# A change to a kernel

A Trainium2 kernel in Tile. Each change is traced through the code before it is run; then its result is given, and at the end why.

## The inputs

From the reference program:

~~~python
D_MODEL = 1024
BATCH = 1
SEQ = 1024
DEPTH = 1
MEM_LEN = 256
NORM_EPS = 1e-6
HALF_STEP = 0.5
D_FF = 2816
RWKV_HEADS = 8
RWKV_HEAD_DIM = 64
RWKV_WIDTH = RWKV_HEADS * RWKV_HEAD_DIM
DECAY_LORA = 64
AAA_LORA = 64
GATE_LORA = 128
RWKV_GN_EPS = 64e-5
RWKV_SIZES = (RWKV_WIDTH, RWKV_WIDTH, RWKV_WIDTH, DECAY_LORA, AAA_LORA, GATE_LORA)
RWKV_COLS = 3 * RWKV_WIDTH + DECAY_LORA + AAA_LORA + GATE_LORA
SWA_Q_HEADS = 8
SWA_KV_HEADS = 2
SWA_GROUP = SWA_Q_HEADS // SWA_KV_HEADS
SWA_HEAD_DIM = 64
SWA_SIZES = (SWA_Q_HEADS * SWA_HEAD_DIM, SWA_KV_HEADS * SWA_HEAD_DIM, SWA_KV_HEADS * SWA_HEAD_DIM)
SWA_COLS = SWA_Q_HEADS * SWA_HEAD_DIM + 2 * SWA_KV_HEADS * SWA_HEAD_DIM
WINDOW = 128
BLOCK = 128
ROPE_THETA = 500000.0
ROPE_DIM = SWA_HEAD_DIM // 4
MEM_HEADS = 4
MEM_HEAD_DIM = 128
MEM_WIDTH = MEM_HEADS * MEM_HEAD_DIM
N_BRANCH = 3
BRANCH_WIDTH = 512
IN_SIZES = (RWKV_COLS, SWA_COLS, MEM_WIDTH, N_BRANCH * D_MODEL)
NEG_INF = -1e30
~~~

The reference program's inputs, by name, type and shape:

~~~text
x: float32 [1, 1024, 1024]
mem: float32 [1, 256, 1024]
positions: int32 [1, 1024]
ffn1_pre_g: float32 [1, 1024]
ffn1_w_in: float32 [1, 1024, 5632]
ffn1_w_out: float32 [1, 2816, 1024]
ffn1_post_g: float32 [1, 1024]
mix_pre_g: float32 [1, 1024]
w_in: float32 [1, 1024, 6144]
gate_b: float32 [1, 3072]
rwkv_mu: float32 [1, 1792]
rwkv_w0: float32 [1, 512]
rwkv_w_up: float32 [1, 64, 512]
rwkv_a0: float32 [1, 512]
rwkv_a_up: float32 [1, 64, 512]
rwkv_g_up: float32 [1, 128, 512]
rwkv_k_k: float32 [1, 512]
rwkv_k_a: float32 [1, 512]
rwkv_r_k: float32 [1, 8, 64]
rwkv_gn_g: float32 [1, 512]
rwkv_gn_b: float32 [1, 512]
swa_sinks: float32 [1, 8]
mem_norm_g: float32 [1, 1024]
mem_w_kv: float32 [1, 1024, 1024]
w_branch: float32 [1, 3, 512, 1024]
w_out: float32 [1, 1024, 1024]
mix_post_g: float32 [1, 1024]
ffn2_pre_g: float32 [1, 1024]
ffn2_w_in: float32 [1, 1024, 5632]
ffn2_w_out: float32 [1, 2816, 1024]
ffn2_post_g: float32 [1, 1024]
~~~

## The kernel

This version passes the check below. Parts that the changes do not touch are left out, as marked.

~~~python
import contextlib
import numpy as np
import concourse.bacc as bacc
import concourse.bass as bass
import concourse.tile as tile
from concourse import mybir
from concourse.bass_utils import run_bass_kernel_spmd
F32 = mybir.dt.float32
F32R = mybir.dt.float32r
I32 = mybir.dt.int32
ALU = mybir.AluOpType
ACT = mybir.ActivationFunctionType
AXX = mybir.AxisListType.X
P = 128
T = 1024
TH = 512
D = 1024
KD = D // P
DFF = 2816
KF = DFF // P
MEM = 256
EPS = 1e-6
KO = KF // 2
OUT_PHASES = {"ffn1": ("a11", "s1", "s2", "s3", "s4", "a22", "a12"), "ffn2": ("a11", "s1", "s2", "s4", "s3", "a12", "a22")}
OUT_FACTOR = {"a11": "b11", "s1": "t1", "s2": "t2", "s4": "b22", "s3": "t3", "a12": "b21", "a22": "t4"}
FACTORS = ("b11", "t1", "t2", "b22", "t3", "b21", "t4")
# ... lines 27 to 34 stand in the diff
TAIL = ((0, 0, TH // 2), (0, TH // 2, TH))
NPAIR = 4
MAIN_PSUM = ("po", "px", "py", "pr", "pgate", "pq", "pb", "pw")
OPS = 8
KEEP = KO - OPS
RAWS = 4
KH = KD // 2
BRANCHES = (0, 2, 1)
# ... lines 43 to 48 stand in the diff
NC_ = T // C
DECAY = float(np.exp(-0.5))
GN_EPS = 64e-5
THETA = 500000.0
def _two_pi_parts():
    rest, parts = 2.0 * np.pi, []
    for _ in range(2):
        parts.append(float(np.ldexp(np.floor(np.ldexp(rest, 8 + 11 * len(parts))), -8 - 11 * len(parts))))
        rest -= parts[-1]
    return parts + [float(np.float32(rest))]
TWO_PI_PARTS = _two_pi_parts()
VECS = [
    ("ffn1_pre_g", 8), ("ffn1_post_g", 8), ("mix_pre_g", 8), ("mix_post_g", 8),
# ... lines 62 to 66 left out
_o = 0
for _n, _c in VECS:
    VOFF[_n] = (_o, _c)
    _o += _c
NVEC = _o
class Builder:
    def __init__(self, nc, tc, io):
        self.nc, self.tc, self.io = nc, tc, io
# ... lines 75 to 85 stand in the diff
                seq += items
                first = [("win", f) for f in MIX_FIRST]
# ... lines 88 to 95 stand in the diff
                seq += items
        self.seq = seq
        self.raws = []
# ... lines 99 to 106 stand in the diff
            elif kind == "out":
                self.raws += [(self.io[name][i[1]][:, b], "out" if n else None) for n, b in enumerate(OUT_BLOCKS[i[0]])]
            else:
                self.raws += [(self.io[name][i][:, q], None) for q in halves]
        self.raw_pos, self.raw_ready = 0, []
        self.stage = self.stage_pool = self.out_raws = None
        self.raw_then = {}
        self.lead, self.urgent = 300, 1000
# ... lines 115 to 118 left out
        pool, tag, bufs = {None: (self.wpool, "w_raw", RAWS), "in": (self.stage_pool, "t", 8), "out": (self.stage_pool, "w_raw2", self.out_raws)}[stage]
        return pool.tile([P, TH], F32, tag=tag, name="w_raw", bufs=bufs).rearrange("p (k c) -> p k c", c=P)
    def raw(self):
        used = self.raw_pos - len(self.raw_ready)
        while self.raw_pos < min(used + RAWS, len(self.raws)):
# ... lines 124 to 128 left out
            self.raw_ready.append(t)
            self.raw_pos += 1
            self.raw_then.get(self.raw_pos, lambda: None)()
        return self.raw_ready.pop(0)
    def operand(self, x, engine=None, pool=None):
        bufs = KEEP if pool else OPS
        pool = pool or self.wpool
        hi = pool.tile([P, 4, P], F32R, tag="w_hi", name="w_hi", bufs=bufs)
        self.nc.scalar.copy(hi, x)
        lo = pool.tile([P, 4, P], F32R, tag="w_lo", name="w_lo", bufs=bufs)
        (engine or self.nc.vector).tensor_tensor(lo, x, hi.bitcast(F32), ALU.subtract)
        return hi, lo
    def operands(self):
        V, G = self.nc.vector, self.nc.gpsimd
        for name, i in self.seq:
            kind = name.partition("_")[2]
            e1, e2 = V, G if name in ("mkv_k", "mkv_v") else V
            if kind == "out":
                yield (name, i), self.out_operand(name, *i)
                continue
            a1 = self.raw()
            if kind in ("lower", "upper"):
                yield (name, i), self.operand(a1)
                continue
            if kind != "rest":
                yield (name, i), self.operand(a1, e1)
            a2 = self.raw()
            if kind != "rest":
                yield (name, i), self.operand(a2, e2)
            if kind in ("rest", "pair"):
# ... lines 159 to 170 left out
        V = self.nc.vector
# ... lines 172 to 191 left out
    def prefetch(self):
        with self.tc.high_priority(offset=self.lead):
            while self.op_pos < self.op_base + OPS:
                o = next(self.gen, None)
                if o is None:
                    return
                self.ops_ready.append(o)
                self.op_pos += 1
    def take(self, name, i, hold=False):
        if not hold:
            self.op_base = self.op_use
        self.prefetch()
        key, op = self.ops_ready.pop(0)
        assert key == (name, i), (key, name, i)
        self.op_use += 1
        return op
# ... lines 208 to 216 left out
    def mm3(self, out, w, x, first, last, **kw):
# ... lines 218 to 221 left out
        mm(out, wl, xh, start=False, stop=last, **kw)
    def project(self, w, u, outs):
        for k in range(KD):
            for h, o in outs.items():
                self.mm3(o, self.block(w, k), u[k][h], k == 0, k == KD - 1)
    def product(self, ps, w, x, first=False, last=False):
        for k in range(KH):
            self.mm3(ps, tuple(t[:, k] for t in w), x[k], first and k == 0, last and k == KH - 1, skip_group_check=True)
    def psum(self, name="mm", tag=None):
        tag = tag or ("mm" if name in MAIN_PSUM else "bg")
        return self.pmm.tile([P, TH], F32, tag=tag, name=name, bufs=4)
    def rstd(self, sqs, width, pool, n=TH, columns=False, quick=False, between=None, tag=None):
        nc = self.nc
        V = nc.vector
        nb = n // P
        ps = self.psum("ps_ms", tag)
        for j in range(nb):
            for i, sq in enumerate(sqs):
                mm = nc.tensor.matmul(ps[:, j : j + 1], sq[:, j * P : (j + 1) * P], self.ones, start=i == 0, stop=i == len(sqs) - 1)
                if between:
                    self.tc.keep_in_program_order(mm)
        m, y, hm, q = (pool.tile([P, 4], F32, tag="rs" + t, name="rs" + t, bufs=2)[:, :nb] for t in "myhq")
        with self.tc.high_priority(offset=self.lead):
            V.tensor_scalar(m, ps[:, :nb], 1.0 / width, EPS, ALU.mult, ALU.add)
            if quick:
                V.reciprocal(y, m)
                nc.scalar.activation(y, y, ACT.Sqrt)
            else:
                V.tensor_scalar(y.bitcast(I32), m.bitcast(I32), 1, None, ALU.logical_shift_right)
                V.tensor_scalar(y.bitcast(I32), y.bitcast(I32), -1, 0x5F3759DF, ALU.mult, ALU.add)
            V.tensor_scalar(hm, m, -0.5, None, ALU.mult)
            for _ in range(1 if quick else 3):
                V.tensor_tensor(q, y, y, ALU.mult)
                V.tensor_tensor(q, q, hm, ALU.mult)
                V.scalar_tensor_tensor(y, q, 1.5, y, ALU.add, ALU.mult)
        if between:
            between()
        out = self.psum("ps_rs", tag)
        with self.tc.high_priority(offset=self.lead):
            for j in range(nb):
                mm = nc.tensor.matmul(out[:, j * P : (j + 1) * P], y[:, j : j + 1].broadcast_to([P, P]), self.ident, start=True, stop=True)
                if between:
                    self.tc.keep_in_program_order(mm)
        return (out, y) if columns else out
# ... lines 266 to 272 stand in the diff
        for x in xs:
            sq = pool.tile([P, n], F32, tag=f"sq{n}", name="sq", bufs=3)
            nc.scalar.activation(sq, x, ACT.Square)
# ... lines 276 to 282 stand in the diff
        xs = [t[h][:, lo:hi] for t in x]
        rs = self.rstd([self.sum_squares(xs, pool)], D, pool, hi - lo, tag=tag)[:, : hi - lo]
        for k in range(KD):
            if lo == 0:
                u[k][h] = self.u_tile(), self.u_tile()
            t = pool.tile([P, TH], F32, tag="un", name="un", bufs=2)[:, : hi - lo]
            self.nc.vector.scalar_tensor_tensor(t, xs[k], self.vec(gname, k), rs, ALU.mult, ALU.mult)
            self.split(t, *(y[:, lo:hi] for y in u[k][h]))
    def u_tile(self, dtype=F32R):
        return self.upool.tile([P, TH], dtype, tag="u", name="u")
    def acc_tiles(self):
        out = self.new_u()
        for h in (0, 1):
            for k in range(KD):
                out[k][h] = self.qpool.tile([P, TH], F32, tag="acc", name="acc", bufs=16)
        return out
    def project_first(self, u, h, raws):
        for raw, f in zip(raws, MIX_FIRST):
# ... lines 301 to 311 stand in the diff
        self.fs = {"b11": [], "b21": []}
        for k in range(KD):
            if k < KH:
                hi, lo = self.u_tile(), self.u_tile()
            else:
                hi, lo = (self.qpool.tile([P, TH], F32R, tag="r2", name="r2", bufs=8) for _ in (0, 1))
            self.split(xs[k][0], hi, lo)
            self.fs["b11" if k < KH else "b21"].append((hi, lo))
    def factors_begin(self, pool):
# ... lines 321 to 327 stand in the diff
        V = self.nc.vector
        fs, t2, t3 = self.fs, self.t2, self.t3
        x11, x21, x12, x22 = self.quarters(xs)
        cut = lambda *ts: [t[:, part[1] : part[2]] for t in ts]
        for k in range(KH):
            V.tensor_tensor(*cut(t3[k], x22[k], x12[k]), ALU.subtract)
            V.tensor_tensor(*cut(t2[k], t3[k], x11[k]), ALU.add)
            self.split(*cut(t2[k], *fs["t2"][k]))
        for k in range(KH):
            t1 = pool.tile([P, TH], F32, tag="up" if k < 2 else "m1", name="t1", bufs=2)
            V.tensor_tensor(*cut(t1, x12[k], x11[k]), ALU.subtract)
            self.split(*cut(t1, *fs["t1"][k]))
    def factors_end(self, xs):
        V = self.nc.vector
        fs = self.fs
        x11, x21, x12, x22 = self.quarters(xs)
        quarter = lambda: self.qpool.tile([P, TH], F32R, tag="acc", name="f", bufs=16)
        for k in range(KH):
            V.tensor_tensor(self.t2[k], x21[k], self.t2[k], ALU.subtract)
        fs["t3"] = [(quarter(), quarter()) for _ in range(KH)]
        fs["t4"] = [(quarter(), quarter()) for _ in range(KH)]
        for x, n in ((self.t3, "t3"), (x22, "b22"), (self.t2, "t4")):
# ... lines 350 to 426 stand in the diff
        nc, fs = self.nc, self.fs
        V = nc.vector
        ahead = j < FIRST[f]
        name = f + ("_rest" if ahead else "_pair")
        if ahead:
            px = self.psum("px")
            m1 = pool.tile([P, TH], F32, tag="m1", name="m1", bufs=2)
            g0 = pool.tile([P, TH], F32, tag="gate", name="g", bufs=5)
            nc.sync.dma_start(m1, first_d[j, 0])
            nc.sync.dma_start(g0, first_d[j, 1])
        else:
            px, _, g0 = self.ffn_in_gate(name, j, pool)
        def out(ps, what):
            t = pool.tile([P, TH], F32, tag="px", name=what, bufs=3)
            with self.tc.high_priority(offset=self.lead):
                if ahead:
                    V.tensor_tensor(t, ps, m1, ALU.add)
                else:
                    nc.scalar.copy(t, ps)
            return t
        pz = self.psum("pz")
        self.product(px, self.take(name, j), fs["t2"], ahead)
        x = out(px, "u1")
        self.product(pz, self.take(name, j), fs["t1"], True)
        z = out(pz, "m5")
        self.product(px, self.take(name, j), fs["t3"])
        up = pool.tile([P, TH], F32, tag="up", name="up", bufs=2)
        with self.tc.high_priority(offset=self.lead):
            V.tensor_tensor(up, px, z, ALU.add)
        self.product(pz, self.take(name, j), fs["b22"], last=True)
        g1 = pool.tile([P, TH], F32, tag="gate", name="g", bufs=5)
        V.tensor_tensor(g1, pz, x, ALU.add)
        nc.scalar.activation(g1, g1, ACT.Silu)
# ... lines 460 to 462 left out
        if j % 2:
            store("b22", g1)
            p0, t3 = self.even
            V.tensor_tensor(t3, g1, t3, ALU.subtract)
            store("t3", t3)
            t2 = temp("h2")
            V.tensor_tensor(t2, t3, p0, ALU.add)
            store("t2", t2)
        self.product(px, self.take(name, j), fs["t4"], last=True)
        if ahead:
            V.tensor_tensor(m1, m1, px, ALU.add)
            V.tensor_tensor(g0, g0, m1, ALU.mult)
        else:
            V.tensor_tensor(g0, g0, px, ALU.mult)
        if j % 2:
            store("b21", g0)
# ... lines 479 to 496 left out
        with self.tc.high_priority(offset=self.lead):
# ... lines 498 to 503 left out
    def out_step(self, ps, w, x, first, last, cols=slice(0, TH), ms=range(4)):
        for m in ms:
            self.mm3(ps[m][:, cols], tuple(t[:, m] for t in w), tuple(t[:, cols] for t in x), first, last, skip_group_check=True)
    def out_evict(self, ph, ps, acc, cols=slice(0, TH)):
        o, h = {"a11": (0, 0), "a12": (0, 0), "s2": (0, 1), "s4": (0, 1), "s1": (4, 1), "s3": (4, 1), "a22": (4, 0)}[ph]
        for m in range(4):
            if h not in acc[o + m]:
                acc[o + m][h] = self.qpool.tile([P, TH], F32, tag="acc", name="acc", bufs=16)
# ... lines 512 to 521 left out
        kept, self.between = [], None
# ... lines 523 to 531 left out
        def steps(ph, a, b, part=None, keep=False):
# ... lines 533 to 577 left out
        self.between = lambda: steps("a22", 2, 5, a, True)
# ... lines 579 to 581 left out
        self.between = lambda: steps("a22", 3, 5, b, True)
        yield a, "all"
        self.between = None
# ... lines 585 to 587 left out
        h, lo, hi = part
# ... lines 589 to 596 left out
    def post_norm(self, acc, part, gcol, xr, pool, save=None, tag=None, sq=None, banks=()):
        nc = self.nc
        h, lo, hi = part
        cols = slice(h * TH + lo, h * TH + hi)
        xs = [acc[k][h][:, lo:hi] for k in range(KD)]
        end = save is self.io["out"]
        with self.tc.high_priority(offset=self.urgent if end else 0):
            sq = sq or self.sum_squares(xs, pool)
            for k in banks:
                x, xs[k] = xs[k], self.qpool.tile([P, TH], F32, tag="acc", name="acc", bufs=16)[:, lo:hi]
                nc.scalar.copy(xs[k], x)
        rs = self.rstd([sq], D, pool, hi - lo, quick=end, between=self.between if end else None, tag=tag)[:, : hi - lo]
# ... lines 609 to 617 left out
    def mixer_consts(self, cp):
        nc, io = self.nc, self.io
        V = nc.vector
# ... lines 621 to 665 left out
    def rwkv_block(self, f, u, out):
        nc = self.nc
        if self.first:
            raw = self.first.pop(0)
        else:
            raw = self.raw_tile()
# ... lines 672 to 675 left out
        cur, before = (self.chunked(raw[:, i : i + T], out) for i in (8, 7))
        nc.vector.tensor_tensor(out, before, cur, ALU.subtract)
        nc.vector.scalar_tensor_tensor(out, out, self.vec("rwkv_mu", f), cur, ALU.mult, ALU.add)
    def raw_tile(self):
        raw = self.rawpool.tile([P, T + 8], F32, tag="raw", name="raw", bufs=len(MIX_FIRST))
# ... lines 681 to 685 left out
    def rwkv_prep(self, u, pool, pk_d, ab_d, bonus_d):
        nc = self.nc
        V, S = nc.vector, nc.scalar
# ... lines 689 to 698 left out
        S.activation(self.sg, gd, ACT.Tanh, scale=0.5)
# ... lines 700 to 766 left out
        V = nc.vector
# ... lines 768 to 777 left out
    def rwkv_chain(self, pool, pk_d, inv_d, y):
        nc = self.nc
        V, S, G = nc.vector, nc.scalar, nc.gpsimd
        mm = nc.tensor.matmul
        sv = None
        lo, hi = slice(0, 64), slice(64, 128)
# ... lines 784 to 786 left out
        for c in range(NC_):
# ... lines 788 to 848 left out
            py = self.psum("y")
            outs = [(p, q, py[ROWS[q], p * C : (p + 1) * C]) for p in range(NPAIR) for q in (0, 1)]
# ... lines 851 to 854 left out
            S.copy(y[:, :, c * C : (c + 1) * C], v3(py))
            if c < NC_ - 1:
                sv = sv2
    def rwkv_finish(self, pool, y, bonus_d, ya_d):
        nc = self.nc
        V, S = nc.vector, nc.scalar
        rs = pool.tile([P, NPAIR, T], F32, name="yrs", bufs=1)
        halves = [(p, slice(h * TH, (h + 1) * TH)) for p in range(NPAIR) for h in (0, 1)]
        for p, cols in halves:
            sq = pool.tile([P, TH], F32, tag="fin", name="ysq", bufs=3)
            S.activation(sq, y[:, p, cols], ACT.Square)
            ps = self.psum("var")
            nc.tensor.matmul(ps, self.bones, sq, start=True, stop=True)
            S.activation(rs[:, p, cols], ps, ACT.Ln, bias=self.gn_eps, scale=1.0 / C)
        for p in range(NPAIR):
            S.activation(rs[:, p], rs[:, p], ACT.Exp, scale=-0.5)
        for p, cols in halves:
            bo = pool.tile([P, TH], F32, tag="fin", name="bo_in", bufs=3)
            nc.sync.dma_start(bo, bonus_d[p][:, cols])
            r = rs[:, p, cols]
            V.scalar_tensor_tensor(r, y[:, p, cols], self.vec("rwkv_gn_g", p), r, ALU.mult, ALU.mult)
            V.scalar_tensor_tensor(r, r, self.vec("rwkv_gn_b", p), bo, ALU.add, ALU.add)
            pg = self.psum("gup")
# ... lines 878 to 880 left out
    def gate_block(self, g, u, pool, gate_d):
        ps = {h: self.psum("pgate") for h in (0, 1)}
        self.project(self.strip("win", 24 + g), u, ps)
        self.gate_out(g, ps, pool, gate_d)
    def gate_out(self, g, ps, pool, gate_d):
        t = pool.tile([P, T], F32, tag="gate", name="gate", bufs=2)
        for h in (0, 1):
            self.nc.scalar.activation(t[:, h * TH : (h + 1) * TH], ps[h], ACT.Tanh, scale=0.5, bias=self.half_gb[:, g : g + 1])
        self.nc.sync.dma_start(gate_d[g], t)
    def gate_blocks_by_half(self, gs, u, pool, gate_d, between):
        ws = [self.strip("win", 24 + g, n > 0) for n, g in enumerate(gs)]
        ps = [{h: self.psum("pgate") for h in (0, 1)} for _ in gs]
        for h in (0, 1):
            for w, p in zip(ws, ps):
                self.project(w, u, {h: p[h]})
            if h == 0:
                out = between()
        for g, p in zip(gs, ps):
            self.gate_out(g, p, pool, gate_d)
        return out
    def memory_load(self, pool):
# ... lines 902 to 924 stand in the diff
            w = self.strip("mkv_k", h)
            ps = self.psum("pq")
            for k in range(KD):
                self.mm3(ps[:, :MEM], self.block(w, k), (hi[:, k], lo[:, k]), k == 0, k == KD - 1)
            t = pool.tile([P, MEM], F32, tag="km", name="km", bufs=2)
            V.tensor_tensor(t, ps[:, :MEM], rs, ALU.mult)
            nc.scalar.dma_start(km_d[:, h], t)
        pv = [self.psum("pq") for _ in (0, 1)]
        for s in range(4):
            w = [tuple(x.rearrange("p b c -> p (b c)") for x in op) for op in self.strip("mkv_v", s)]
            for a in (0, 1):
                k = 2 * s + a
                for i in (0, 1):
                    cols = slice(i * P, (i + 1) * P)
                    self.mm3(pv[i], (hi[:, k, cols], lo[:, k, cols]), w[a], k == 0, k == KD - 1)
        for i in (0, 1):
            t = pool.tile([P, 512], F32, tag="vm", name="vm", bufs=2)
            nc.scalar.activation(t, pv[i], ACT.Copy, scale=col[:, i : i + 1])
            nc.scalar.dma_start(vm_d[:, i], t)
    def rope_tables(self, pool, cos, sin):
        nc, io = self.nc, self.io
        V = nc.vector
        n = pool.tile([P, T], F32, name="turns", bufs=1)
        nc.scalar.dma_start(n.bitcast(I32), io["pos"].broadcast_to([P, T]))
# ... lines 949 to 952 left out
        V.tensor_scalar(n, ang, float(1.0 / (2.0 * np.pi)), magic, ALU.mult, ALU.add)
        V.tensor_scalar(n, n, magic, None, ALU.subtract)
        for c in TWO_PI_PARTS:
            V.scalar_tensor_tensor(ang, n, -c, ang, ALU.mult, ALU.add)
# ... lines 957 to 959 left out
        nc.scalar.activation(cos, n, ACT.Sin, scale=-1.0, bias=self.half_pi)
        V.tensor_scalar(sin, sin, self.rope_c[:, 1:2], None, ALU.mult)
    def rotate(self, x, sw, cos, sin):
        V = self.nc.vector
        V.tensor_tensor(x, x, cos, ALU.mult)
        V.tensor_tensor(sw, sw, sin, ALU.mult)
        V.tensor_tensor(x, x, sw, ALU.add)
# ... lines 967 to 970 left out
    def att_block(self, f, u, pool, att_d, halves, width=T):
        nc = self.nc
        ps = {h: self.psum("pq") for h in halves}
        self.project(self.strip("win", f), u, ps)
        n = len(halves) * TH
        t = pool.tile([P, width], F32, tag="gate", name="att", bufs=2)[:, :n]
# ... lines 977 to 979 left out
    def swa(self, pool, att_d, cos, sin, kd, vt, yb_d):
        nc = self.nc
        V, S = nc.vector, nc.scalar
# ... lines 983 to 1044 left out
    def mem_attention(self, pool, att_d, km, vm, yc_d):
        nc = self.nc
        V, S = nc.vector, nc.scalar
        mm = nc.tensor.matmul
        scale = float(128 ** -0.5)
# ... lines 1050 to 1080 left out
    def load_y(self, y_d, tile, tile_in):
        out = [[(tile(), tile()) for _ in range(4)] for _ in (0, 1)]
        for h in (0, 1):
            for k in range(4):
                t = tile_in()
                self.nc.sync.dma_start(t, y_d[:, k, h * TH : (h + 1) * TH])
                self.split(t, *out[h][k])
        return out
    def branch(self, i, y, pool, gate_d, mg, halves=(0, 1), between=None):
        for q in range(4):
            w = self.strip("wb", 4 * i + q)
            parts = [(h,) for h in halves] if q == 3 and between else [halves]
            for n, part in enumerate(parts):
                if n:
                    out = between()
                self.branch_strip(i, q, w, y, pool, gate_d, mg, part)
        return out if between else None
    def branch_strip(self, i, q, w, y, pool, gate_d, mg, halves):
        nc = self.nc
        V = nc.vector
        n = len(halves) * TH
        cols = slice(halves[0] * TH, halves[0] * TH + n)
        for o2 in (0, 1):
            o = 2 * q + o2
            g = pool.tile([P, T], F32, tag="gate", name="gin", bufs=2)[:, :n]
            nc.scalar.dma_start(g, gate_d[i * KD + o][:, cols])
            ps = {h: self.psum("pb") for h in halves}
# ... lines 1108 to 1110 left out
            for j, h in enumerate(halves):
                gh = g[:, j * TH : (j + 1) * TH]
                if i == BRANCHES[0]:
                    V.scalar_tensor_tensor(mg[o][h], gh, 1.0, ps[h], ALU.add, ALU.mult)
                    continue
                V.scalar_tensor_tensor(gh, gh, 1.0, ps[h], ALU.add, ALU.mult)
                nc.gpsimd.tensor_tensor(mg[o][h], mg[o][h], gh, ALU.add)
    def mixer_first(self, u, pool, att_d):
        self.first = [self.raw_tile() for _ in MIX_FIRST]
# ... lines 1120 to 1123 left out
    def mixer(self, u, cp, close_raws, att_d, gate_d, km_d, vm_d):
        nc, tc, io = self.nc, self.tc, self.io
        pk_d = tc.dram_tile([NC_, P, NPAIR, 5 * C], F32, name="pk_d")
        ab_d = tc.dram_tile([NC_, NPAIR, 2, C, C], F32, name="ab_d")
        inv_d = tc.dram_tile([NC_, NPAIR, 2, C, C], F32, name="inv_d")
        bonus_d = tc.dram_tile([NPAIR, P, T], F32, name="bonus_d")
        y_d = [tc.dram_tile([P, 4, T], F32, name=f"y{i}_d") for i in range(3)]
        self.wc = cp.tile([P, NC_, NPAIR], F32, name="wc")
        self.sg = cp.tile([P, T], F32, name="sg")
        with tc.tile_pool(reuse_waits="tile", name="prep", bufs=6) as pool:
            self.rwkv_prep(u, pool, pk_d, ab_d, bonus_d)
        close_raws()
# ... lines 1136 to 1147 stand in the diff
                self.rwkv_chain(pool, pk_d, inv_d, y)
                self.rwkv_finish(pool, y, bonus_d, y_d[0])
                for g in range(GATES_FIRST, GATES_EARLY):
                    self.gate_block(g, u, gp, gate_d)
            with tc.tile_pool(reuse_waits="tile", name="att", bufs=1) as ap, tc.tile_pool(name="attw", bufs=2) as pool:
                cos = ap.tile([P, T], F32, name="cos")
                sin = ap.tile([P, T], F32, name="sin")
                kd = [ap.tile([P, T], F32, name=f"kd{i}") for i in (0, 1)]
                vt = ap.tile([P, T // P, P], F32, name="vt")
                km = ap.tile([P, 4, MEM], F32, name="km_in")
                vm = ap.tile([P, 2, 512], F32, name="vm_in")
                nc.sync.dma_start(km, km_d)
                nc.sync.dma_start(vm, vm_d)
# ... lines 1161 to 1172 left out
                with tc.tile_pool(reuse_waits="tile", name="v", bufs=1) as p2:
                    v = p2.tile([P, T], F32, name="v_in")
                    nc.sync.dma_start(v, att_d[1])
                    for a in (0, 1):
                        ps = self.psum("vtr")
                        for b in range(4):
                            nc.tensor.transpose(ps[:, b * P : (b + 1) * P], v[:, (a * 4 + b) * P : (a * 4 + b + 1) * P], self.ident)
                        nc.scalar.copy(vt[:, a * 4 : a * 4 + 4], ps.rearrange("p (b c) -> p b c", c=P))
                self.mem_attention(pool, att_d, km, vm, y_d[2])
                self.swa(pool, att_d, cos, sin, kd, vt, y_d[1])
                for g in range(GATES_EARLY, 22):
                    self.gate_block(g, u, gp, gate_d)
                with tc.tile_pool(reuse_waits="tile", name="yin", bufs=4) as p2:
                    i = BRANCHES[0]
                    yin = lambda: p2.tile([P, TH], F32, tag="yin", name="yin", bufs=4)
                    y = self.gate_blocks_by_half((22, 23), u, gp, gate_d, lambda: self.load_y(y_d[i], self.u_tile, yin))
                    mg = self.u_by_half(F32)
                    y = self.branch(i, y, gp, gate_d, mg, between=lambda: self.load_y(y_d[BRANCHES[1]], self.u_tile, yin))
                    self.branch(BRANCHES[1], y, gp, gate_d, mg)
        return mg, gate_d, y_d
    def last_branches(self, mg, gate_d, y_d):
        merged = self.new_u()
        with self.tc.tile_pool(reuse_waits="tile", name="branch", bufs=2) as pool:
            tile = lambda: pool.tile([P, TH], F32R, tag="y", name="y", bufs=16)
            with self.tc.high_priority(offset=self.lead):
                y = self.load_y(y_d[BRANCHES[2]], tile, self.res_tile)
            for h in (0, 1):
                self.branch(BRANCHES[2], y, pool, gate_d, mg, (h,))
                for o in range(KD):
                    last = h == 1 and o == KD - 1
                    hi = self.u_tile()
                    lo = self.qpool.tile([P, TH], F32R, tag="hid", name="hid", bufs=3) if last else self.u_tile()
                    self.split(mg[o][h], hi, lo)
                    merged[o][h] = (hi, lo)
        return merged
    def u_by_half(self, dtype):
        out = self.new_u()
        for h in (0, 1):
            for k in range(KD):
                out[k][h] = self.u_tile(dtype)
        return out
    def out_projection(self, merged, acc):
        for part in HALVES:
            h, lo, hi = part
            for o in range(KD):
                w = self.strip("wout", o)
                ps = self.psum("pw")
                for k in range(KD):
# ... lines 1221 to 1226 stand in the diff
             tc.tile_pool(reuse_waits="tile", name="w", bufs=1) as self.wpool, \
             tc.tile_pool(reuse_waits="tile", name="pmm", bufs=8, space=bass.MemoryType.PSUM) as self.pmm:
            self.plan()
            self.vecs = cp.tile([P, NVEC], F32, name="vecs")
            nc.scalar.dma_start(self.vecs, io["vecs"])
            self.ones = cp.tile([P, 1], F32, name="ones")
            nc.vector.memset(self.ones, 1.0)
# ... lines 1234 to 1241 left out
            h1 = tc.dram_tile([P, KD, T], F32, name="h1")
            h2 = tc.dram_tile([P, KD, T], F32, name="h2")
            gate_d = tc.dram_tile([24, P, T], F32, name="gate_d")
            km_d = tc.dram_tile([P, 4, MEM], F32, name="km_d")
            vm_d = tc.dram_tile([P, 2, 512], F32, name="vm_d")
            fact_d = tc.dram_tile([len(FACTORS), KO, P, TH], F32, name="fact_d")
            first_d = tc.dram_tile([max(FIRST.values()), 2, P, TH], F32, name="first_d")
            self.upool = outer.enter_context(tc.tile_pool(reuse_waits="tile", name="u", bufs=32, side="right"))
            quarters = lambda: tc.tile_pool(reuse_waits="tile", name="quarters", bufs=16, side="right")
# ... lines 1251 to 1262 stand in the diff
                self.rawpool = raws.enter_context(tc.tile_pool(reuse_waits="tile", name="raws", bufs=len(MIX_FIRST)))
                self.mixer_consts(mixc)
                with tc.tile_pool(reuse_waits="tile", name="ffn_out", bufs=2) as pool:
                    acc = self.new_u()
                    for part, what in self.ffn_outs("ffn1", fact_d, acc, pool):
                        if what != "pre":
                            xr = self.residual(io["xT"], part, self.res_tile)
                            self.post_norm(acc, part, lambda k: self.post1[:, k : k + 1], xr, pool, h1, "bg")
                        if what != "post":
                            self.pre_norm(acc, part, "mix_pre_g", u, pool, "mm" if what == "pre" else "bg")
                    self.mixer_first(u, pool, att_d)
            mixed = self.mixer(u, mixc, raws.close, att_d, gate_d, km_d, vm_d)
            consts.close()
            with quarters() as self.qpool:
                merged = self.last_branches(*mixed)
                x = self.acc_tiles()
                projection = self.out_projection(merged, x)
                post = lambda part, xr, pool: self.post_norm(x, part, lambda k: self.vec("mix_post_g", k), xr, pool, h2)
                part = next(projection)
                with tc.tile_pool(reuse_waits="tile", name="out_proj", bufs=2) as pool:
                    post(part, self.residual(h1, part, self.res_tile), pool)
# ... lines 1284 to 1290 stand in the diff
                with tc.tile_pool(reuse_waits="tile", name="ffn_out", bufs=2) as pool, \
                     tc.tile_pool(reuse_waits="tile", name="keep", bufs=KEEP) as self.keep:
                    acc = self.new_u()
                    xr = {}
                    for part, what in self.ffn_outs("ffn2", fact_d, acc, pool):
                        h, lo, hi = part
                        if what == "squares":
                            sq = self.sum_squares([acc[k][h] for k in range(KD)], pool)
# ... lines 1299 to 1301 left out
                        self.post_norm(acc, part, lambda k: self.post2[:, k : k + 1], [t[:, lo:hi] for t in xr[h]], pool, io["out"],
                                       "bg", sq if what == "post" else None, () if what == "post" else range(4, 8))
# ... lines 1304 to 1319 left out
def host_inputs(inputs):
    g = {n: np.asarray(a) for n, a in inputs.items()}
    arrays = {
        "xT": _feature_major(g["x"][0]),
# ... lines 1324 to 1334 left out
        "win": _strips(g["w_in"][0]),
# ... lines 1336 to 1341 left out
def make(arrays):
    nc = bacc.Bacc("TRN2", target_bir_lowering=False, num_devices=1)
    io = {}
    for name, a in arrays.items():
        io[name] = nc.dram_tensor(f"in_{name}", a.shape, mybir.dt.from_np(a.dtype), kind="ExternalInput").ap()
    io["out"] = nc.dram_tensor("out", [P, KD, T], F32, kind="ExternalOutput").ap()
# ... lines 1348 to 1356 left out
~~~

## The check

Each version is built for the chip and then run in the instruction-level simulator with its race detector on. The run must end, and the outputs must be finite and agree with the reference within bounds. A version can fail by a data race, a semaphore race, a deadlock, NaN or inf, wrong values, a read of memory that it has not written, or a refusal by the build. The simulator fills memory that was never written with NaN and refuses most reads of bytes that still belong to an earlier tile. Tile gives a tile its slot at its first write; tiles of one tag take their slots in the order in which the code first writes them, while other ready work may be reordered; a deadlock over slots is found when the kernel is built. The race detector takes semaphore waits and drains, with what follows from them, as order. Queue order serves between TensorE's matmuls and transposes, except in the row-tile case below; on another engine it does not order a compute instruction's write after an earlier compute instruction's read, whatever the distance. It also counts as data races, when nothing orders them, two engines on one PSUM bank and 32-partition quadrant, reads included; two matmuls from different row tiles of one tiling mode into one bank and quadrant; and two Pool instructions in which different Q7 cores both read or both write the same 16 partitions, the cores being counted from each operand's start partition. A wait on an engine's compute instruction covers its earlier compute instructions. Most reads of SBUF or PSUM bytes last written under another tensor's name are refused, padding included.

## Change 1, to the kernel above

~~~diff
--- before.py
+++ after.py
@@ -27,8 +27,9 @@
 OUT_BLOCKS = {"a11": (0,), "s1": (1, 2), "s2": (0,), "s3": (0, 1), "s4": (3,), "a22": (2,), "a12": (3,)}
 OUT_AHEAD = 6
 OUT_RAWS = {"ffn1": 2, "ffn2": 4}
-FIRST = {"ffn1": 13, "ffn2": 13}
+FIRST = {"ffn1": 16, "ffn2": 14}
 UNSCALED = 6
+WARM = 14
 MIX_FIRST = (12, 13, 8, 4)
 FILL = (18, 19, 14, 15)
 HALVES = ((0, 0, TH), (1, 0, TH))
@@ -43,6 +44,7 @@
 ATT_BLOCKS = (18, 19, 14, 15, 16, 17, 20, 21, 22, 23)
 GATES_EARLY = 13
 GATES_FIRST = 8
+GATES_MEM = 4
 ATT_ROW = {f: i for i, f in enumerate(ATT_BLOCKS)}
 NEG = -1e30
 C = 64
@@ -75,11 +77,8 @@
     def plan(self):
         seq = []
         for f in ("ffn1", "ffn2"):
-            if f == "ffn1":
-                items = [(f + "_" + q, j) for q in ("lower", "upper") for j in (0, 1)]
-            else:
-                items = [(f + "_gate", j) for j in (0, 1)]
-            items += [(f + "_gate", j) for j in range(2, FIRST[f])] + [(f + "_rest", j) for j in range(FIRST[f])]
+            items = [(f + "_" + q, j + i) for j in range(0, FIRST[f], 2) for q in ("lower", "upper") for i in (0, 1)]
+            items += [(f + "_rest", j) for j in range(FIRST[f])]
             items += [(f + "_pair", j) for j in range(FIRST[f], KF)]
             items += [(f + "_out", (ph, i)) for ph in OUT_PHASES[f] for i in range(KO)]
             if f == "ffn1":
@@ -88,8 +87,9 @@
                 seq += first + [("win", f) for f in FILL] + first
                 seq += [("win", f) for p in range(NPAIR) for f in (8 + p, 4 + p, p) if f not in MIX_FIRST]
                 seq += [("win", j) for j in ATT_BLOCKS]
+                seq += [("win", 24 + g) for g in range(GATES_MEM)]
                 seq += [(n, i) for n in ("mkv_k", "mkv_v") for i in range(4)]
-                seq += [("win", 24 + g) for g in range(24)]
+                seq += [("win", 24 + g) for g in range(GATES_MEM, 24)]
                 seq += [("wb", 4 * i + q) for i in BRANCHES + BRANCHES[2:] for q in range(4)]
                 seq += [("wout", o) for o in range(KD)] * 2
             else:
@@ -99,8 +99,8 @@
         for name, i in seq:
             f, _, kind = name.partition("_")
             halves = (slice(0, 4), slice(4, 8))
-            if kind in ("gate", "rest", "pair"):
-                for j in (i,) if kind == "gate" else (i, i + KF):
+            if kind in ("rest", "pair"):
+                for j in (i, i + KF):
                     self.raws += [(self.io[f + "_in"][j][:, q], "in" if j >= KF else None) for q in halves]
             elif kind in ("lower", "upper"):
                 self.raws += [(self.io[f + "_in"][i][:, halves[kind == "upper"]], None)]
@@ -266,7 +266,7 @@
     def split(self, x, hi, lo):
         self.nc.scalar.copy(hi, x)
         self.nc.vector.tensor_tensor(lo, x, hi.bitcast(F32), ALU.subtract)
-    def sum_squares(self, xs, pool, engine=None):
+    def sum_squares(self, xs, pool):
         nc = self.nc
         n = xs[0].shape[1]
         acc = None
@@ -276,7 +276,7 @@
             if acc is None:
                 acc = sq
             else:
-                (engine or nc.vector).tensor_tensor(acc, acc, sq, ALU.add)
+                nc.vector.tensor_tensor(acc, acc, sq, ALU.add)
         return acc
     def pre_norm(self, x, part, gname, u, pool, tag=None):
         h, lo, hi = part
@@ -301,11 +301,11 @@
             w, o = self.strip("win", f), self.psum("pr")
             self.project(w, u, {h: o})
             self.nc.scalar.copy(raw[:, 8 + h * TH : 8 + (h + 1) * TH], o)
-    def factors_norm(self, xs, part, gname, pool, rs=None, engine=None):
+    def factors_norm(self, xs, part, gname, pool, rs=None, between=None):
         h, lo, hi = part
         xs = [x[h][:, lo:hi] for x in xs]
         if rs is None:
-            rs = self.rstd([self.sum_squares(xs, pool, engine)], D, pool, hi - lo)[:, : hi - lo]
+            rs = self.rstd([self.sum_squares(xs, pool)], D, pool, hi - lo, between=between)[:, : hi - lo]
         for k in (0, 4, 1, 5, 2, 6, 3, 7):
             self.nc.vector.scalar_tensor_tensor(xs[k], xs[k], self.vec(gname, k), rs, ALU.mult, ALU.mult)
     def factors_first(self, xs):
@@ -321,7 +321,7 @@
         fs = self.fs
         for n in ("t2", "b22", "t1"):
             fs[n] = [(self.u_tile(), self.u_tile()) for _ in range(KH)]
-        self.t2, self.t3 = ([pool.tile([P, TH], F32, tag="t", name="t", bufs=8) for _ in range(KH)] for _ in (0, 1))
+        self.t3, self.t2 = ([pool.tile([P, TH], F32, tag="t", name="t", bufs=8) for _ in range(KH)] for _ in (0, 1))
     def quarters(self, xs):
         return ([xs[k + a][h] for k in range(KH)] for h in (0, 1) for a in (0, KH))
     def factors_part(self, xs, part, pool):
@@ -350,77 +350,93 @@
             for k in range(KH):
                 self.split(x[k], *fs[n][k])
     def unscaled_gates(self, f, x, pool, first_d):
-        nc, V, G = self.nc, self.nc.vector, self.nc.gpsimd
+        nc, V = self.nc, self.nc.vector
         raw = [(self.u_tile(), self.u_tile()) for _ in range(KD)]
+        lower, upper = raw[:KH], raw[KH:]
         def split(ks):
             for k in ks:
                 hi, lo = raw[k]
                 g = self.vec(f + "_pre_g", k)
                 nc.scalar.activation(hi, x[k][0], ACT.Copy, scale=g)
                 V.scalar_tensor_tensor(lo, x[k][0], g, hi.bitcast(F32), ALU.mult, ALU.subtract)
-        def half(name, j, xs, last):
-            ps = self.psum("py" if last else "px")
-            self.product(ps, self.take(f + "_" + name, j), xs, True, True)
-            return ps
-        def finish(m1, g):
-            G.tensor_tensor(m1, m1, rs, ALU.mult)
+        def scale(t, ps):
+            with self.tc.high_priority(offset=self.urgent):
+                V.tensor_tensor(t, ps, rs, ALU.mult)
+        m_tile = lambda: pool.tile([P, TH], F32, tag="t", name="m1", bufs=8)
+        self.prefetch()
+        split(range(KH))
+        done = []
+        done += self.gate_pair(f, 0, lower, upper, pool, m_tile, between=lambda: split(range(KH, KD)))
+        sq = self.sum_squares([t[0] for t in x], pool)
+        ps = self.rstd([sq], D, pool, between=lambda: done.extend(self.gate_pair(f, 2, lower, upper, pool, m_tile)))
+        rs = self.u_tile(F32)
+        with self.tc.high_priority(offset=self.lead):
+            nc.scalar.copy(rs, ps)
+        for j, (m, g) in enumerate(done):
+            V.tensor_tensor(m, m, rs, ALU.mult)
             V.tensor_tensor(g, g, rs, ALU.mult)
-            nc.scalar.activation(g, g, ACT.Silu)
-            return m1, g
-        split(range(KH))
-        m = [self.gate_product(half("lower", j, raw[:KH], False), pool) for j in (0, 1)]
-        split(range(KH, KD))
-        done = [(a, self.gate_sum(half("upper", j, raw[KH:], True), a, pool)) for j, a in enumerate(m)]
-        sq = self.sum_squares([t[0] for t in x], pool, G)
-        def gate(j):
-            a = self.gate_product(half("gate", j, raw[:KH], False), pool)
-            return a, self.gate_sum(half("gate", j, raw[KH:], True), a, pool)
-        done.append(gate(2))
-        ps = self.rstd([sq], D, pool)
-        rs = self.u_tile(F32)
-        nc.scalar.copy(rs, ps)
-        for j in range(UNSCALED):
-            if j >= len(done):
-                done.append(gate(j))
-            self.store_first(first_d, j, *finish(*done[j]))
-            if j == 2:
-                self.factors_norm(x, HALVES[0], f + "_pre_g", pool, rs)
-                self.factors_first(x)
-    def gate_product(self, px, pool):
-        x = pool.tile([P, TH], F32, tag="px", name="m1", bufs=3)
-        with self.tc.high_priority(offset=self.urgent):
-            self.nc.scalar.copy(x, px)
-        return x
-    def gate_sum(self, py, x, pool):
-        g = pool.tile([P, TH], F32, tag="gate", name="g", bufs=5)
-        with self.tc.high_priority(offset=self.urgent):
-            self.nc.vector.tensor_tensor(g, py, x, ALU.add)
-        return g
-    def store_first(self, first_d, j, m1, g):
-        self.nc.gpsimd.dma_start(first_d[j, 0], m1)
+            self.store_first(first_d, j, m, g, g)
+        self.factors_norm(x, HALVES[0], f + "_pre_g", pool, rs)
+        self.factors_first(x)
+        for j in range(4, UNSCALED, 2):
+            for i, (m, g) in enumerate(self.gate_pair(f, j, lower, upper, pool, m_tile, scale)):
+                self.store_first(first_d, j + i, m, g, g)
+    def gate_pair(self, f, j, lower, upper, pool, m_tile, evict=None, between=None, silu=False):
+        def copy(t, ps, func=ACT.Copy):
+            with self.tc.high_priority(offset=self.urgent):
+                self.nc.scalar.activation(t, ps, func)
+        pss, ms, gs = [], [], []
+        for i in (0, 1):
+            ps = self.psum("px")
+            self.product(ps, self.take(f + "_lower", j + i), lower, True)
+            pss.append(ps)
+            ms.append(m_tile())
+            (evict or copy)(ms[-1], ps)
+        if between:
+            between()
+        for i, ps in enumerate(pss):
+            self.product(ps, self.take(f + "_upper", j + i), upper, last=True)
+            gs.append(pool.tile([P, TH], F32, tag="gate", name="g", bufs=5))
+            copy(gs[-1], ps, ACT.Silu) if silu else (evict or copy)(gs[-1], ps)
+        return list(zip(ms, gs))
+    def store_first(self, first_d, j, m, g, x=None):
+        if x is not None:
+            self.nc.scalar.activation(g, x, ACT.Silu)
+        self.nc.gpsimd.dma_start(first_d[j, 0], m)
         self.nc.gpsimd.dma_start(first_d[j, 1], g)
+    def gates_ahead(self, f, j, pool, first_d):
+        px = lambda: pool.tile([P, TH], F32, tag="px", name="m1", bufs=3)
+        for i, (m, g) in enumerate(self.gate_pair(f, j, self.fs["b11"], self.fs["b21"], pool, px, silu=True)):
+            self.store_first(first_d, j + i, m, g)
     def ffn_in(self, f, x, fact_d, first_d, parts, norm, pre=None):
         nc, V = self.nc, self.nc.vector
         with self.tc.tile_pool(reuse_waits="tile", name="ffn_in", bufs=2) as pool:
             self.stage, self.stage_pool = "in", pool
+            ahead = iter(range(UNSCALED if pre else 0, FIRST[f], 2))
+            between = lambda: self.gates_ahead(f, next(ahead), pool, first_d)
             if pre:
                 pre(pool)
+                between()
             self.factors_begin(pool)
             for part in parts:
-                norm(part, pool)
+                norm(part, pool, between)
                 self.factors_part(x, part, pool)
             self.factors_end(x)
-            for j in range(UNSCALED if pre else 0, FIRST[f]):
-                self.store_first(first_d, j, *self.ffn_in_gate(f + "_gate", j, pool)[1:])
+            for j in ahead:
+                self.gates_ahead(f, j, pool, first_d)
             for j in range(KF):
                 self.ffn_in_pair(f, j, pool, fact_d, first_d)
     def ffn_in_gate(self, name, j, pool):
         nc, fs = self.nc, self.fs
         px, py = self.psum("px"), self.psum("py")
         self.product(px, self.take(name, j), fs["b11"], True)
-        x = self.gate_product(px, pool)
+        x = pool.tile([P, TH], F32, tag="px", name="m1", bufs=3)
+        with self.tc.high_priority(offset=self.urgent):
+            nc.scalar.copy(x, px)
         self.product(py, self.take(name, j), fs["b21"], True, True)
-        g = self.gate_sum(py, x, pool)
+        g = pool.tile([P, TH], F32, tag="gate", name="g", bufs=5)
+        with self.tc.high_priority(offset=self.urgent):
+            nc.vector.tensor_tensor(g, py, x, ALU.add)
         nc.scalar.activation(g, g, ACT.Silu)
         return px, x, g
     def ffn_in_pair(self, f, j, pool, fact_d, first_d):
@@ -902,23 +918,27 @@
         self.mem_x = pool.tile([P, KD, MEM], F32, name="mem_x", bufs=1)
         for a in (0, KH):
             self.nc.sync.dma_start(self.mem_x[:, a : a + KH], self.io["memT"][:, a : a + KH])
-    def memory_kv(self, pool, km_d, vm_d):
+    def memory_norm(self, pool):
         nc, x = self.nc, self.mem_x
         V = nc.vector
-        hi = pool.tile([P, KD, MEM], F32R, name="mem_hi", bufs=1)
-        lo = pool.tile([P, KD, MEM], F32R, name="mem_lo", bufs=1)
+        self.mem_hi = pool.tile([P, KD, MEM], F32R, name="mem_hi", bufs=1)
+        self.mem_lo = pool.tile([P, KD, MEM], F32R, name="mem_lo", bufs=1)
         for k in range(KD):
             g = self.vec("mem_norm_g", k)
-            nc.scalar.activation(hi[:, k], x[:, k], ACT.Copy, scale=g)
-            V.scalar_tensor_tensor(lo[:, k], x[:, k], g, hi[:, k].bitcast(F32), ALU.mult, ALU.subtract)
-        parts = []
+            nc.scalar.activation(self.mem_hi[:, k], x[:, k], ACT.Copy, scale=g)
+            V.scalar_tensor_tensor(self.mem_lo[:, k], x[:, k], g, self.mem_hi[:, k].bitcast(F32), ALU.mult, ALU.subtract)
+        self.mem_parts = []
         for a in (0, KH):
             sq = pool.tile([P, KH, MEM], F32, tag="mem_sq", name="mem_sq", bufs=1)
             nc.scalar.activation(sq, x[:, a : a + KH], ACT.Square)
             s = pool.tile([P, MEM], F32, tag="mem_ss", name="mem_ss", bufs=2)
             V.tensor_reduce(s, sq.rearrange("p k t -> p t k"), AXX, ALU.add)
-            parts.append(s)
-        ps, col = self.rstd(parts, D, pool, MEM, True)
+            self.mem_parts.append(s)
+    def memory_kv(self, pool, km_d, vm_d, between):
+        nc = self.nc
+        V = nc.vector
+        hi, lo = self.mem_hi, self.mem_lo
+        ps, col = self.rstd(self.mem_parts, D, pool, MEM, True, between=between)
         rs = pool.tile([P, MEM], F32, name="mem_rs", bufs=1)
         nc.scalar.copy(rs, ps[:, :MEM])
         for h in range(4):
@@ -1136,12 +1156,13 @@
         with tc.tile_pool(reuse_waits="tile", name="gates", bufs=2) as gp:
             with tc.tile_pool(reuse_waits="tile", name="mem", bufs=1) as mp:
                 self.memory_load(mp)
+                self.memory_norm(mp)
                 with tc.tile_pool(reuse_waits="tile", name="inv", bufs=1) as pool:
                     self.rwkv_invert(pool, ab_d, inv_d)
                 for f in ATT_BLOCKS:
                     self.att_block(f, u, gp, att_d, (0,) if f in FILL else (0, 1))
-                self.memory_kv(mp, km_d, vm_d)
-            for g in range(GATES_FIRST):
+                self.memory_kv(mp, km_d, vm_d, lambda: [self.gate_block(g, u, gp, gate_d) for g in range(GATES_MEM)])
+            for g in range(GATES_MEM, GATES_FIRST):
                 self.gate_block(g, u, gp, gate_d)
             with tc.tile_pool(reuse_waits="tile", name="chain", bufs=2) as pool:
                 y = pool.tile([P, NPAIR, T], F32, name="y", bufs=1)
@@ -1221,6 +1242,14 @@
                     self.mm3(ps[:, : hi - lo], self.block(w, k), tuple(t[:, lo:hi] for t in merged[k][h]), k == 0, k == KD - 1)
                 self.nc.scalar.copy(acc[o][h][:, lo:hi], ps[:, : hi - lo])
             yield part
+    def warm(self, x):
+        nc = self.nc
+        with self.tc.high_priority(offset=self.urgent):
+            nc.vector.memset(x, 0.0)
+            nc.scalar.activation(x[:, :1], x[:, :1], ACT.Square)
+            ps = self.psum("ps_ms")
+            for _ in range(WARM):
+                nc.tensor.matmul(ps[:, :P], x[:, P : 2 * P], x[:, 2 * P : 3 * P], start=True, stop=True)
     def build(self):
         nc, tc, io = self.nc, self.tc, self.io
         with contextlib.ExitStack() as outer, tc.tile_pool(reuse_waits="tile", name="consts", bufs=1) as cp, \
@@ -1251,12 +1280,15 @@
             u = self.new_u()
             with quarters() as self.qpool:
                 x = self.acc_tiles()
-                load = lambda h, ks: [nc.sync.dma_start(x[k][h], io["xT"][:, k, h * TH : (h + 1) * TH]) for k in ks]
-                self.raw_then = {2: lambda: load(0, range(KH, KD)), 6: lambda: load(1, range(KH)), 8: lambda: load(1, range(KH, KD))}
+                load = lambda h, ks, e=nc.sync: [e.dma_start(x[k][h], io["xT"][:, k, h * TH : (h + 1) * TH]) for k in ks]
+                self.raw_then = {1: lambda: load(0, (2,)), 2: lambda: load(0, range(KH, KD)),
+                                 6: lambda: load(1, range(KH)), 8: lambda: load(1, range(KH, KD))}
+                self.warm(x[KD - 1][1])
                 with tc.high_priority(offset=self.urgent):
-                    load(0, range(KH))
+                    load(0, (0,))
+                    load(0, (1, 3), nc.scalar)
                 self.ffn_in("ffn1", x, fact_d, first_d, HALVES[1:],
-                            lambda part, pool: self.factors_norm(x, part, "ffn1_pre_g", pool, engine=nc.gpsimd),
+                            lambda part, pool, between: self.factors_norm(x, part, "ffn1_pre_g", pool, between=between),
                             lambda pool: self.unscaled_gates("ffn1", x, pool, first_d))
                 consts, raws = contextlib.ExitStack(), contextlib.ExitStack()
                 mixc = consts.enter_context(tc.tile_pool(reuse_waits="tile", name="mixc", bufs=1))
@@ -1284,7 +1316,7 @@
                     xr = self.residual(h1, HALVES[1], lambda: self.u_tile(F32))
                     self.factors_norm(x, part, "ffn2_pre_g", pool)
                     self.factors_first(x)
-                def ready(part, pool):
+                def ready(part, pool, between):
                     post(part, [t[:, part[1] : part[2]] for t in xr], pool)
                     self.factors_norm(x, part, "ffn2_pre_g", pool)
                 self.ffn_in("ffn2", x, fact_d, first_d, projection, ready)
~~~

### Trace

1. The diff, hunk by hunk.
   - Constants: `FIRST` becomes 16/14, `WARM` = 14, `GATES_MEM` = 4.
   - `plan`: lower/upper items in groups of four, `gate` items gone, four `win` strips moved ahead of `mkv`. The raw list loses its `gate` case.
   - `sum_squares` and `factors_norm`: `engine` dropped, `between` added.
   - `factors_begin`: names `t3` and `t2` swapped.
   - `unscaled_gates` rewritten. New `gate_pair` (PSUM tag `mm`, SBUF tags `t`, `px`, `gate`) and `gates_ahead`; `store_first` rewritten. `ffn_in` and `ffn_in_gate` adapted.
   - `memory_kv` split into `memory_norm` and a part with `between`, and its call sites.
   - New `warm` (tag `acc` tile, PSUM tag `bg`), new order of `xT` loads, `ready` gains an argument.

2. Does the plan match the order of `take`? For j=0 the plan gives lower 0, lower 1, upper 0, upper 1. `gate_pair` takes `_lower` j+0, j+1, then `_upper` j+0, j+1. ffn1 has j = 0, 2, ..., 14: `unscaled_gates` runs 0 and 2, then `range(4, UNSCALED, 2)` gives 4. `ahead` is 6, 8, 10, 12, 14: 6 after `pre`, 8 inside `factors_norm` (one part in `HALVES[1:]`), and 10, 12, 14 in the loop. In ffn2 `ready` never calls `between`, so the loop runs 0..12. All 16 and 14 gates come exactly once, and the assert in `take` holds.

3. Does each operand hold the right weights? `lower` and `upper` each append one raw, halves[0] or halves[1] of `_in[i]`, and `operands` takes one raw for these kinds. The old `gate` kind took the same two halves in turn. For ffn2 the array name is built alike, so the index is legal up to 13.

4. The mixer's `win` order: the ten attention blocks, then `rstd` in `memory_kv` calls `between`, giving 24..27, then `mkv_k` and `mkv_v`, then `range(GATES_MEM, GATES_FIRST)` gives 28..31. The plan lists the same. The `between` gates use pool `gates` and tag `mm`, while `rstd` holds one `bg` bank and its small tiles.

5. `gate_pair` reads PSUM inside an open group. `product(ps, ..., lower, True)` starts at k=0 and does not stop; ScalarE copies `ps`; then `product(ps, ..., upper, last=True)` adds without start. Is the partial sum safe? The Trainium skill's PSUM page says that hardware allows a synchronised mid-group read, and accumulation continues where the bits are set; the matmuls of `product` here also carry `skip_group_check=True`. Each gate has its own bank, so no other `first_mm` clears them. Tile orders the copy against the next matmul on that bank. m = lower and g = lower + upper, which is what the old sum gave.

6. Scaling: for `done`, both m and g are multiplied by `rs` before `store_first` applies Silu. For j=4, `scale` multiplies PSUM by the SBUF `rs`, one PSUM input on VectorE, then Silu follows. `gates_ahead` uses normalised factors and Silu straight from PSUM, with no second Silu because x is None. All agree with what `ffn_in_pair` reads.

7. Is every `x[k][0]` loaded before `split(range(KH))` in program order? Tiles 0, 1 and 3 are loaded before `ffn_in`; tile 2 only by `raw_then[1]`. The new `self.prefetch()` precedes the split. It builds 8 operands, and `raw` runs RAWS ahead, so raw_pos reaches 7+4 = 11. Keys 1, 2, 6 and 8 all fire, so tile 2 and all the rest are written first. The starting `op_base` and `op_pos` are in lines left out; the first `take` sets `op_base` to `op_use` in any case. This closes as long as the unchanged counters start at zero.

8. `warm`: `memset` writes all 512 columns of `x[7][1]`, so the matmul operands [P:2P] and [2P:3P] are written, zeros. The in-place Square touches column 0. The 14 fp32 matmuls write 128 columns of one bank on the same row tile, queue order sufficing. The later DMA into `x[7][1]` at raw_pos 8 waits for these reads through Tile. The bank is never read.

9. Tag `acc` has 16 slots for 16 x tiles. The first writer is now `x[7][1]`. Can this block `factors_end`? It is freed by the `b22` split, which writes `u` tiles and needs no `acc` slot. t3's factors need 8, with x11, x12, x21 giving 12; `t4` then has 4 plus x22's 4. No cycle.

10. Tag `u`, 32 slots: raw 16, `rs` 1, b11 8 = 25. `t2`, `t1` and `b22` need 24 more; 7 are free, and raw plus `rs` release 17 after gate 5. 7+17 = 24, exact, and none of those releases waits on a later `u` write, since the j=4 pair stands before `factors_begin`.

11. Tag `t`, 8 slots: six m tiles, each freed by its store; then eight t3/t2 tiles, first written in `factors_part`. The swapped names only alter `tile()` order, not first writes. Could raw tiles of stage `in` enter while t2/t3 live? They start at raw index 34. Before `factors_end` ffn1 has taken ops 0..19, and `prefetch` reaches op 26 and raw 29. ffn2 has taken none. No clash.

12. Tag `gate`, 5 slots: `done` holds 4 before `rs` exists. Gate 5's write, the sixth, needs a store of gate 0, which stands earlier and depends on `rs` only. `rs` depends on matmuls kept in program order after pair 2, and pair 2 needs only slots 3 and 4. Tag `px` has 3 and `gates_ahead` holds 2. PSUM `mm` has 4 with two live per pair; `bg` holds `ps_ms` and `ps_rs`.

13. `keep_in_program_order` in the new `rstd` calls: gate matmuls between the two groups need weights, u or raw, and free slots, never `y` or `rs`. No circular wait. In `factors_norm` for half 1, pair 8 uses b11 and b21, set by `factors_first`.

14. `memory_norm` runs while pool `inv` is open. Its tiles belong to `mem`, which was already open around `inv`, with unchanged tags and sizes. `mem_ss` has two buffers for two parts, both held until `rstd`. `mem_hi` and `mem_lo` are written before the `mkv` products.

15. `first_d` grows to 16 entries in DRAM through `max(FIRST.values())`. `ffn_in_pair` reads j<16 or j<14, all stored. FIRST is even, so each pair of gates ends on one side of the limit. Removed helpers have no printed callers left.

16. Weighing: no fault was met. The riskiest new accesses are the split's read of `x[2][0]`, closed by `self.prefetch()` ahead of it, and the exact fit of tag `u`, closed by gate pair 4 preceding `factors_begin`. The forecast is that the build finishes and values agree.

Verdict before the run: it passes the check (chance of passing: 85 in 100).

### Result

The version passed the check. It also gave the right result on a Trainium2 chip.

## Why change 1 passed

A near version read memory that it had not written, or went out of bounds:

~~~text
RuntimeError: Attempt to read data for sbuf tensor acc_93 (id: 13) accessed memory that's uninitialized
~~~

From that version to this one:

~~~diff
--- before.py
+++ after.py
@@ -364,4 +364,5 @@
                 V.tensor_tensor(t, ps, rs, ALU.mult)
         m_tile = lambda: pool.tile([P, TH], F32, tag="t", name="m1", bufs=8)
+        self.prefetch()
         split(range(KH))
         done = []
~~~

`unscaled_gates` could most easily have broken at its first `split(range(KH))`, which reads `x[0][0]` to `x[3][0]`. `build` loads only tiles 0, 1 and 3 directly: `load(0, (0,))` and `load(0, (1, 3), nc.scalar)`. Tile 2 is loaded by a callback, `1: lambda: load(0, (2,))`, which fires inside `raw()` when `raw_pos` becomes 1.

The line `self.prefetch()` ahead of the split draws the first weights, so the callback's DMA is traced before the read and Tile orders the two.

The near version lacks only that line. There the first `raw()` in the printed code comes from the first `take`, inside `gate_pair`, after the split. The read of `x[2][0]` then stands before its load, and Tile has no earlier write to wait for. The message, `acc_93 ... accessed memory that's uninitialized`, fits: x tiles are named `acc`. It does not name the index, but `x[2][0]` follows by elimination, being the only one of the four without an earlier load.

Tiles 4 to 7 of half 0 are safe even there, because their split is the `between` call, after two takes.

The deciding rule comes from the code and the message: a callback's write must stand in program order before its reader. How the near version behaves on a chip: not run.

The trace in hindsight. Step 7 decided it: it traced tile 2 to key 1 and closed it with the added `self.prefetch()`. Its count holds: eight operands of one raw each, the eighth call with used = 7, so `raw_pos` reaches 11 and keys 1, 2, 6 and 8 fire.

One step is false, without effect on the verdict. Step 14 says that `memory_norm` runs while pool `inv` is open, but the diff calls `self.memory_norm(mp)` before the `with` that opens `inv`. Its tiles do belong to `mem`, as the step says. The recounts agree: 7+17 = 24 `u` slots in step 10, and op 26, raw 29 and index 34 in step 11.

Step 7 rested on left-out lines for the starting counters, and step 15 on printed callers alone. The pass settles for this build the slot cycles doubted in steps 9, 10 and 12, and that the early callbacks fire in time.

To carry over. When a load is moved into a callback that fires as another stream advances, find the call that advances that stream to the callback's key and check that it stands in program order before the first read of each tile loaded that way.
